# A change to a kernel

A Trainium2 kernel in raw Bass. Each change is traced through the code before it is run; then its result is given, and at the end why.

## The inputs

From the reference program:

~~~python
D_MODEL = 1024
BATCH = 1
SEQ = 512
DEPTH = 2
N_MIXERS = 2
SSM_GROUP = 16
SSM_GROUPS = D_MODEL // SSM_GROUP
SSM_STATE = 64
CONV_WIDTH = 3
FFN_HIDDEN = ((8 * D_MODEL + 3 * 256 - 1) // (3 * 256)) * 256
N_SSM_LAYERS = (DEPTH + 1) // 2
N_CONV_LAYERS = DEPTH // 2
RMS_EPS = 1e-6
DT_MIN = 1e-3
DT_MAX = 1e-1
N_ATTN_LAYERS = (DEPTH + 1) // 2
N_HGRN_LAYERS = DEPTH // 2
ATTN_HEAD_DIM = 64
ATTN_HEADS = D_MODEL // ATTN_HEAD_DIM
DILATED_PATTERNS = ((128, 1), (512, 4), (2048, 16))
N_GROUPS = len(DILATED_PATTERNS)
ROPE_THETA = 10000.0
HGRN_EXPAND = 128
HGRN_HEADS = D_MODEL // HGRN_EXPAND
HGRN_DK = HGRN_EXPAND
HGRN_DV = D_MODEL // HGRN_HEADS
HGRN_CHUNK = 64
D_FF = 4 * D_MODEL
LN_EPS = 1e-5
DEEPNORM_ALPHA = (2 * DEPTH) ** 0.25
DEEPNORM_BETA = (8 * DEPTH) ** -0.25
F32 = jnp.float32
_drawn_inputs = setup_inputs
def setup_inputs(seed=0):
    out = dict(first_inputs(seed))
    for name, value in second_inputs(seed + 1).items():
        if name != "x":
            out[name + "_2"] = value
    return out
def setup_inputs(seed=0):
    import zlib
    import numpy as np
    out = dict(_drawn_inputs(seed))
    spreads = {}
    factors = {'norm1_g': 4.498,
     'norm2_g': 6.319,
     'b_ada': 2.91,
     'ssm_a_re': 64.0,
     'ssm_a_im': 47.384,
     'ssm_log_step': 55.64,
     'ssm_b_re': 64.0,
     'ssm_b_im': 64.0,
     'ssm_c_re': 64.0,
     'ssm_c_im': 64.0,
     'final_g': 2.819,
     'hgrn_norm_g_2': 24.077,
     'lb_logits_2': 8.0}
    for name, (base, spread) in spreads.items():
        noise = np.random.default_rng([zlib.crc32(name.encode()), seed]).standard_normal(out[name].shape)
        drawn = base * np.exp(spread * noise) if base else spread * noise
        out[name] = __import__('jax').numpy.asarray(drawn.astype(out[name].dtype))
    for name, factor in factors.items():
        out[name] = (out[name] * factor).astype(out[name].dtype)
    return out
~~~

## The kernel

This version passes the check below. Parts that the changes do not touch are left out, as marked.

~~~python
import itertools
import math
from contextlib import ExitStack
import numpy as np
from concourse import mybir
from concourse.alu_op_type import AluOpType as ALU
F32 = mybir.dt.float32
F32R = mybir.dt.float32r
BF16 = mybir.dt.bfloat16
I32 = mybir.dt.int32
ACT = mybir.ActivationFunctionType
AX = mybir.AxisListType
P = 128
D = 1024
T = 512
KT = D // P
HALF = 4 * 512
# ... lines 18 to 24 left out
N_ADA = 24
N_ADA_PE = 8
ADA2 = [8, 12, 13, 9, 14, 15, 10, 11, 16, 17, 18, 19] + list(range(20, 2 * N_ADA))
ADA2_END = (3, 7, 10, 12)
NEG = -1.0e30
KEY0 = (0, 0, 32, 64)
P_SSM = 0
P_FFN_A = P_SSM + 4
# ... lines 33 to 49 left out
HB = ((6, 0), (6, 0), (6, 4), (6, 4))
# ... lines 51 to 61 left out
    before = 0 if n == 1 else 10 + 12 * (n - 2)
# ... lines 63 to 67 left out
    before = 0 if n == 1 else 8 + 10 * (n - 2)
# ... lines 69 to 85 left out
def build(nc, xT, xU, cT, cC, adap, adaw, bada, norms, s5a, s5bc, s5d, wstream, convw, lnp, hgn, lbl,
          rot, masks, hmask, consts, jsel, gsel, out):
    with ExitStack() as ctx:
        masks = masks.bitcast(BF16)
        def sem(name):
            return ctx.enter_context(nc.semaphore(name))
        def sb(name, shape, dt=F32, c=ctx):
            return c.enter_context(nc.sbuf_tensor(name, shape, dt))
        X = sb("X", [P, KT, T])
        cst = sb("cst", [P, 3 * P + 4])
        ident, ones_d, ones_h = cst[:, 0:P], cst[:, P:2 * P], cst[:, 2 * P:3 * P]
        MODS = sb("MODS", [P, 96])
# ... lines 98 to 106 left out
        land = ExitStack()
        ada_land = [sb("ada_land" + str(i), [P, HALF], c=land) for i in range(4)]
        land.close()
        over = ExitStack()
# ... lines 111 to 114 left out
        over.close()
        Gh = sb("Gh", [P, KT, T], F32R)
        Gl = sb("Gl", [P, KT, T], F32R)
        raw = sb("raw", [P, 2, HALF])
        PS = ctx.enter_context(nc.psum_tensor("PS", [P, 8, 512], F32))
        s5 = ExitStack()
# ... lines 121 to 136 left out
        arow = sb("arow", [P, T], c=s5)
        PH = sb("PH", [P, 7, 32], c=s5)
        SH = sb("SH", [P, 7, 32], c=s5)
        ct = sb("ct", [P, 2 * T], c=s5)
        GS = sb("GS", [P, P + 8], c=s5)
        ABg = sb("ABg", [P, 8, 16], c=s5)
        prm = sb("prm", [P, 24, 32], c=s5)
        yv = sb("yv", [P, T], c=s5)
        pad2 = sb("pad2", [P, 256], c=s5)
        CS = sb("CS", [P, 2, 32, NC_S5], c=s5)
        AP_ = sb("AP_", [P, 2, 9, 32], c=s5)
        QP = sb("QP", [P, 2, 8, 32], c=s5)
        nid = sb("nid", [P, P], F32R, c=s5)
        FT = sb("FT", [P, 2, 4, P], c=s5)
        KPX = sb("KPX", [48, 8 * 240], c=s5)
        KP = KPX[0:16, :].rearrange("p (g n) -> p g n", g=8)
        SD = KPX[32:48, 0:8 * P].rearrange("p (t n) -> p t n", t=8)
        MT = sb("MT", [P, 2, 8, P], c=s5)
        JS = MT[0:1, 0, :, :]
        U_s = sb("U_s", [P, 4, 8, NC_S5], c=s5)
        rt = sb("rt", [P, 2, 4 * NC_S5], c=s5)
# ... lines 158 to 163 stand in the diff
        Wh = sb("Wh", [P, 2, 2 * HALF], F32R, c=ws)
        Wl = sb("Wl", [P, 2, 2 * HALF], F32R, c=ws)
        ws.close()
        WhA, WlA, QKb = [], [], []
        for w, name in ((WhA, "WhA"), (WlA, "WlA")):
            for s in range(2):
                w.append(sb(name + str(s), [P, 8 * 384], F32R))
                QKb.append(sb(name + "_QK" + str(s), [P, 2, T]))
        tmp = sb("tmp", [P, 4, T])
        nv = sb("nv", [P, 3, T])
        mu = sb("mu", [P, T])
        SQA = nv[:, 1, :]
        at = ExitStack()
        ROT = tmp[:, 2:4, :]
        MK = sb("MK", [P, 4, 512], BF16, c=at)
        QK = sb("QK", [P, 6, T], c=at)
        V0 = sb("V0", [P, 6, P], c=at)
        V12 = sb("V12", [P, 4, 2 * P], c=at)
        QKT = ([QKb[x // 2][:, x % 2, :] for x in range(6)], [QK[:, x, :] for x in range(6)])
        swp = (mu, Rn)
        Pr = (nv[:, 0, :], sq[:, 0, :])
# ... lines 185 to 188 left out
        at.close()
        hg = ExitStack()
# ... lines 191 to 202 left out
        Hv = (nv[:, 0, :], nv[:, 2, :])
        Hln = (nv[:, 1, :], HS0)
        Hr = (Rn, HS1)
        Hon = tmp[:, 3, :]
        HV = sb("HV", [P, 4, 256], c=hg)
        SS = sb("SS", [P, 7, P], c=hg)
        hg.close()
        cv = ExitStack()
        CVb = sb("CVb", [P, 2 + T], c=cv)
        adab = sb("adab", [P, 2, HALF], c=cv)
        c_act2 = sb("c_act2", [P, D], c=cv)
        bada2 = sb("bada2", [P, 80], c=cv)
        cv.close()
        consts_in = sem("consts_in")
        s5a_in, bc_in, c_in, cst_in = sem("s5a_in"), sem("bc_in"), sem("c_in"), sem("cst_in")
        land_in = [sem("land_in" + str(i)) for i in range(4)]
        ada_pe, rho_done = sem("ada_pe"), sem("rho_done")
        x_in, js_in = sem("x_in"), sem("js_in")
        xu_in, xu2_in = sem("xu_in"), sem("xu2_in")
        late_in = sem("late_in")
# ... lines 223 to 228 stand in the diff
        free_act = sem("free_act")
        free_dve = sem("free_dve")
        out_done = sem("out_done")
        v_ord = sem("v_ord")
        a_ord = sem("a_ord")
        nm_x = sem("nm_x")
        nm_sq = sem("nm_sq")
        nm_sa = sem("nm_sa")
        nm_mm = sem("nm_mm")
        nm_xs = sem("nm_xs")
        nm_mean = sem("nm_mean")
        nm_v = sem("nm_v")
        nm_r0 = sem("nm_r0")
        nm_t = sem("nm_t")
        nm_h = sem("nm_h")
        nm_l = sem("nm_l")
        nm_xb = sem("nm_xb")
        nm_m2, nm_ctr, nm_y = sem("nm_m2"), sem("nm_ctr"), sem("nm_y")
        acc_half = sem("acc_half")
        class Order:
            def __init__(self, eng, s):
                self.eng, self.s, self.n = eng, s, 0
            def step(self, ins):
                ins.then_inc(self.s, 1)
# ... lines 253 to 255 left out
            def link(self, ins):
                self.step(ins)
                self.sync()
        s5_s = {n: sem("s5_" + n) for n in (
            "mods", "cact", "ab", "sel", "rn", "ru", "abu", "tab", "e", "f", "tr", "ftc", "kx", "kz", "kc", "mt", "inc",
            "xin", "ie", "inter", "yi", "y", "gh", "lm", "gl", "pw", "tabi", "nid", "xu", "u", "f0", "f1", "row", "col", "bb", "dbl", "qpp", "prm_a", "prm_v", "rot1")}
# ... lines 262 to 287 left out
        def w_part(w, wa, p, h, n):
            if P_ATTN <= p < P_ATTNO:
                return wa[p % 2][:, h * n:(h + 1) * n]
            return w[:, p % 2, h * HALF:h * HALF + n]
        def w_high(p, h, n):
            return w_part(Wh, WhA, p, h, n)
# ... lines 294 to 297 left out
        hg_s = {n: sem("hg_" + n) for n in (
# ... lines 299 to 324 left out
            "gl")}
# ... lines 326 to 345 left out
        HID = {"A": 0, "CV": 22, "B": 30, "C": 52, "D": 84}
        @block.sync
        def _(sp):
# ... lines 349 to 353 left out
            for a in range(2):
                sp.dma_start(raw[:, a, :], adap[a]).then_inc(raw_in[a], 16)
# ... lines 356 to 358 left out
            for dst, src in ((NRM[:, :, :], norms), (bada_s[:, :], bada[:, 0:48]), (SD, s5d), (GS[:, :], gsel)):
                sp.dma_start(dst, src).then_inc(consts_in, 16)
            for a in range(6, N_ADA_PE):
                sp.wait_ge(ada_pe, a - 5)
                sp.dma_start(raw[:, a % 2, :], adap[a]).then_inc(raw_in[a % 2], 16)
            sp.dma_start(XU[:, 0:16, :], xU[:, 0:16, :]).then_inc(xu_in, 16)
            sp.dma_start(XU[:, 16:64, :], xU[:, 16:64, :]).then_inc(xu2_in, 16)
            for dst, src in ((LNP[:, :, :], lnp), (CW[:, :, :], convw), (HG[:, :], hgn), (LB[:, 0:2, :], lbl)):
                sp.dma_start(dst, src).then_inc(late_in, 16)
            def load(p, widths):
                for h in range(2):
                    if isinstance(p, int) and p == 0:
                        sp.wait_ge(ada_pe, N_ADA_PE - 1 + h)
                    else:
                        sp.wait_ge(split_l, 2 * p - 1 + h)
                    sp.dma_start(raw[:, h, 0:widths[h]], wstream[p][:, h * HALF:h * HALF + widths[h]]).then_inc(raw_in[h], 16)
# ... lines 375 to 397 left out
            for dst, src in ((ROT[:, :, :], rot[:, :, :]), (MK[:, :, :], masks[:, :, :])):
                sp.dma_start(dst, src).then_inc(late_in, 16)
# ... lines 400 to 402 left out
            for dst, src in ((HM[:, :, :], hmask[:, 0:4 * P].rearrange("p (r k) -> p r k", r=4)), (RST[:, :], hmask[:, 4 * P:4 * P + T])):
                sp.dma_start(dst, src).then_inc(late_in, 16)
# ... lines 405 to 418 left out
        def _(pe):
# ... lines 420 to 443 left out
            for k in range(N_ADA_PE):
                if k == N_ADA_PE - 3:
# ... lines 446 to 454 left out
                else:
                    pe.wait_ge(raw_in[k % 2], 16 if k < 2 else 32)
                    w = raw[:, k % 2, :]
# ... lines 458 to 464 left out
            def s5_transposes(t, c):
# ... lines 466 to 470 left out
                last.then_inc(s5_s["tr"], 1)
            def s5_lags(t):
# ... lines 473 to 488 left out
                last.then_inc(s5_s["kx"], 1)
# ... lines 490 to 518 left out
            def s5_back(t):
                pe.wait_ge(s5_s["yi"], t + 1)
                if t:
                    pe.wait_ge(s5_s["gl"], t)
# ... lines 523 to 529 left out
            def ssm_first(k):
                pe.wait_ge(s5_s["gl"], k + 1)
                for m in range(4):
                    c0 = (k // 4) * HALF + (k % 4) * 512 + m * P
# ... lines 534 to 539 left out
            for t in range(KT):
                b = t % 2
                pe.wait_ge(s5_s["xin"], t + 1)
# ... lines 543 to 551 left out
                last.then_inc(s5_s["ie"], 1)
# ... lines 553 to 581 left out
            def product(p, s, kt, nt, xh, xl, by_k=False, ready=None, lead=4):
                wait_pair(p)
                w = nt * P
                def one(k, m):
                    if ready is not None and m == 0:
                        ready(k)
                    c0 = (k // 4) * HALF + (k % 4) * w + m * P
# ... lines 589 to 605 left out
            def first_product(p, nt, n, lead):
                wait_pair(p)
                s, w = p % 2, nt * P
                def one(k, m, c):
                    c0 = (k // 4) * HALF + (k % 4) * w + m * P
# ... lines 611 to 662 left out
            def last_product(p, n, kt):
                wait_pair(p)
                s = p % 2
                for h in range(2):
                    c = half(h)
                    for i, m in enumerate((0, 2, 1, 3) if n == 1 else range(4)):
                        o = half_tile(p, h, i)
                        for k in range(kt):
                            c0 = (k // 4) * HALF + (k % 4) * 512 + m * P
# ... lines 672 to 680 left out
            for j in range(1, 3):
                product(P_SSM + j, j % 2, KT, 4, Gh, Gl)
            last_product(P_SSM + 3, 1, KT)
            swiglu(P_FFN_A, 1, "A")
# ... lines 685 to 754 left out
            def scores(un, r):
                if r == 0:
                    pe.wait_ge(at_s["qk"], 6 * (un + 1))
                    if un == 0:
                        pe.wait_ge(late_in, 16 * 6)
# ... lines 760 to 852 left out
            def out_part(m, k):
                c0 = (k // 4) * HALF + (k % 4) * 512 + m * P
# ... lines 855 to 877 left out
            def hg_tile(part, m, bank, ks, inc=0):
                p, w, c = part
                s = p % 2
                for k in ks:
                    c0 = (k // 4) * HALF + (k % 4) * w + c + m * P
# ... lines 883 to 888 left out
            def hg_values(part, r, bank, inc=0, ks=range(KT)):
# ... lines 890 to 893 left out
                for k in ks:
                    c0 = (k // 4) * HALF + (k % 4) * w + c
# ... lines 896 to 1001 left out
            def hg_out_part(m, k):
                c0 = (k // 4) * HALF + (k % 4) * 512 + m * P
# ... lines 1004 to 1007 left out
            def out_fill(i):
                if i == 0:
                    pe.wait_ge(split_l, 2 * P_HGRNO + 2)
                    pe.wait_ge(hg_s["sf"], 4 * 4)
                    pe.wait_ge(hg_s["gl"], 6)
# ... lines 1013 to 1020 left out
            for k in (6, 7):
                pe.wait_ge(hg_s["gl"], k + 1)
# ... lines 1023 to 1027 left out
            sq_relu(P_FFN_D, 7, "D")
# ... lines 1029 to 1040 left out
        def _(act):
            o = Order(act, a_ord)
            A = nc.scalar.activation
            def squares(n, ks, h=None):
                c = slice(0, T) if h is None else half(h)
                for k in ks:
# ... lines 1047 to 1054 left out
                    A(SQA if n and k == 0 else sq[:, k % 2, c], X[:, k, c], ACT.Square).then_inc(nm_sq, 1)
            def rsqrt_estimate(n, h):
                c = half(h)
                act.wait_ge(nm_v, 1 + halves_done(n, h))
                o.link(A(nv[:, 1, c], nv[:, 2, c], ACT.Ln))
                A(Rn[:, c], nv[:, 1, c], ACT.Exp, scale=-0.5).then_inc(nm_r0, 1)
            def split(p, widths):
                s = p % 2
                for h in range(2):
                    act.wait_ge(raw_in[h], 16 * (2 + p + 1))
                    if h == 0 and p >= 2:
                        act.wait_ge(acc_ready, 4 * (p - 1))
                    nc.scalar.copy(w_high(p, h, widths[h]), raw[:, h, 0:widths[h]]).then_inc(split_h, 1)
            def split_half(p, h):
                act.wait_ge(raw_in[h], 16 * (2 + p + 1))
# ... lines 1070 to 1074 left out
                nc.scalar.copy(w_high(p, h, w), raw[:, h, 0:w]).then_inc(split_h, 1)
            SECOND = {2: P_CONV + 1, 5: P_FFN_C + 1, 7: P_FFN_D + 1}
            def ahead(p):
                if p + 1 in SECOND.values():
                    split_half(p + 1, 1)
                elif p + 1 < N_PAIRS:
                    split(p + 1, half_width(p + 1))
            def normed(n, h, ks, shift):
                c = half(h)
                for k in ks:
                    act.wait_ge(nm_t, normed_done(n, k, h))
                    if shift is None:
                        nc.scalar.copy(class_half(Hh[:, k, :], h), X[:, k, c].rearrange("p (n r) -> p n r", r=4)).then_inc(nm_h, 1)
                        continue
                    t = tmp[:, k % 4, c]
                    if n == 8:
                        if h and k >= 4:
                            t = centred(0)[:, k - 4, :]
                        A(X[:, k, c], t, ACT.Identity, bias=shift(k), scale=LNP[:, 6, k:k + 1]).then_inc(nm_l, 1)
                        continue
                    A(Hh[:, k, c], t, ACT.Identity, bias=shift(k)).then_inc(nm_h, 1)
                    if n in LN_INDEX:
                        A(X[:, k, c], t, ACT.Identity, bias=shift(k)).then_inc(nm_xb, 1)
            def norm(n, shift=None):
                nc.scalar.preload_act_table_set("natural_log_exp_and_others")
# ... lines 1100 to 1114 left out
                else:
                    normed(n, 0, (6, 7), shift)
                    if n == 8:
                        act.wait_ge(nm_mean, 2 * LN_INDEX[8] + 2)
                        A(mu[:, half(1)], PS[:, norm_bank(8, 1) + 1, half(1)], ACT.Square).then_inc(nm_m2, 1)
# ... lines 1120 to 1126 left out
            A(csb[:, :, :], cs[:, :].rearrange("p (k o) -> p k o", o=1).broadcast_to([P, KT, 32]), ACT.Silu).then_inc(s5_s["cact"], 1)
# ... lines 1128 to 1131 left out
            A(PS[:, 0, 0:224], PH[:, :, :].rearrange("p k i -> p (k i)"), ACT.Sin).then_inc(s5_s["prm_a"], 1)
            A(SH[:, :, :], PH[:, :, :], ACT.Sin, scale=0.5).then_inc(s5_s["prm_a"], 1)
            nc.scalar.preload_act_table_set("natural_log_exp_and_others")
            squares(0, range(2, KT))
            act.wait_ge(nm_v, 1)
            o.link(A(yv[:, :], PS[:, 7, :], ACT.Ln))
            o.link(A(PS[:, 5, :], yv[:, :], ACT.Exp, scale=-0.5))
            A(yv[:, :], PS[:, 5, :], ACT.Square).then_inc(nm_r0, 1)
            act.wait_ge(s5_s["prm_v"], 2)
            nc.scalar.copy(RHO[:, :, 1:], prm[:, 12, :].rearrange("p (i o) -> p i o", o=1).broadcast_to([P, 32, NC_S5 - 1])).then_inc(rho_done, 1)
            act.wait_ge(cst_in, 16)
            nc.scalar.mul(nid[:, :], ident, -1.0).then_inc(s5_s["nid"], 1)
            act.wait_ge(ada_pe, N_ADA_PE)
            nc.scalar.copy(arow[:, :], PS[:, 3, :]).then_inc(s5_s["row"], 1)
            def s5_ft(t, c):
                if t and c == 0:
                    act.wait_ge(s5_s["inc"], t)
                act.wait_ge(s5_s["tr"], 2 * t + c + 1)
                nc.scalar.copy(FT[:, c, :, :].rearrange("p i s -> p (i s)"), PS[:, 1, :]).then_inc(s5_s["ftc"], 1)
            def s5_bb(t):
                if t >= 2:
                    act.wait_ge(s5_s["kx"], t - 1)
                nc.scalar.copy(Bb[:, t % 2].rearrange("p c (i h) -> p c i h", i=4), Ft[:, t % 2, :, :, 0, :])
                nc.scalar.copy(Et[:, t % 2, :, 0, :, :], BC[:, 2:4, 4 * t:4 * t + 4, :]).then_inc(s5_s["bb"], 1)
            def s5_k(t):
                act.wait_ge(s5_s["kx"], t + 1)
                if t:
                    act.wait_ge(s5_s["mt"], 16 * CL * t)
                nc.scalar.copy(KP[:, :, 112:240], PS[0:16, 2:4, :].rearrange("p b (i n) -> p (b i) n", i=4)).then_inc(s5_s["kc"], 1)
            def s5_uu(t):
                if t == 0:
                    act.wait_ge(s5_s["abu"], 1)
                act.wait_ge(s5_s["xu"], t + 1)
                for i in range(4):
                    for g in (i, 4 + i):
                        A(U_s[:, t % 4, g, :], U_s[:, t % 4, g, :], ACT.Identity, scale=AB_U[:, g, t:t + 1], bias=AB_U[:, g, 8 + t:9 + t]).then_inc(s5_s["u"], 1)
            def s5_yi(t):
                act.wait_ge(s5_s["inter"], t + 1)
                if t:
                    act.wait_ge(s5_s["y"], t)
                nc.scalar.copy(Yi[:, :, :, :].rearrange("p j g h -> p g j h"),
                               PS[:, 5, :].rearrange("p (g j h) -> p g j h", g=4, j=8)).then_inc(s5_s["yi"], 1)
            def s5_gelu(t):
                act.wait_ge(s5_s["y"], t + 1)
                o.link(A(PS[:, 7, :], PS[:, 7, :], ACT.Gelu_apprx_tanh))
                nc.scalar.copy(Gh[:, t, :], PS[:, 7, :]).then_inc(s5_s["gh"], 1)
            def s5_gl(t):
                act.wait_ge(s5_s["lm"], t + 1)
                nc.scalar.copy(Gl[:, t, :], PS[:, 7, :]).then_inc(s5_s["gl"], 1)
# ... lines 1181 to 1186 stand in the diff
            s5_uu(0)
            s5_bb(0)
            act.wait_ge(s5_s["dbl"], 1)
            nc.scalar.copy(QPP[:, :, :, :], QP[:, :, :, 8:32]).then_inc(s5_s["qpp"], 1)
            s5_uu(1)
            s5_ft(1, 0)
            s5_k(0)
            s5_ft(1, 1)
            s5_bb(1)
            for t in range(KT):
                if t + 2 < KT:
                    s5_uu(t + 2)
                if t:
                    s5_gl(t - 1)
                if t == KT - 2:
# ... lines 1202 to 1212 stand in the diff
                    s5_bb(t + 2)
            s5_gl(KT - 1)
# ... lines 1215 to 1225 stand in the diff
                        act.wait_ge(hid_f, 2 * (j - 1) + m + 1)
                    if j < 3:
                        act.wait_ge(acc_ready, 4 * p + 3 + m)
                        A(tmp[:, m, :], PS[:, 4 * (p % 2) + 2 + m, :], ACT.Sigmoid).then_inc(hid_t, 1)
                    else:
                        act.wait_ge(acc_half, m + 1)
                        A(tmp[:, m, half(0)], half_tile(p, 0, 2 * m + 1), ACT.Sigmoid).then_inc(hid_t, 1)
                if j < 3:
                    act.wait_ge(hid_t, 2 * j + 2)
                    act.sem_inc(free_act, 1)
            def gate_half1(m):
                p = P_SSM + 3
                act.wait_ge(acc_ready, 4 * p + 2 * m + 2)
                A(tmp[:, m, half(1)], half_tile(p, 1, 2 * m + 1), ACT.Sigmoid).then_inc(hid_t, 1)
            def shift1(k):
                return MODS[:, 24 + k:25 + k]
            nc.scalar.preload_act_table_set("natural_log_exp_and_others")
            squares(1, (6, 7), 0)
            act.wait_ge(s5_s["mods"], 1)
            rsqrt_estimate(1, 0)
# ... lines 1246 to 1252 left out
            nc.scalar.preload_act_table_set("natural_log_exp_and_others")
# ... lines 1254 to 1261 left out
            def up_pair(p, func, g0, nt):
                ahead(p)
                for m in range(nt):
# ... lines 1265 to 1268 left out
                    A(tmp[:, t % 4, :], PS[:, 4 * (p % 2) + m, :], func).then_inc(hid_t, 1)
                hc[0] += nt
                act_free(hc[0])
                for m in range(nt):
                    t = hc[1] + m
                    act.wait_ge(hid_f, 10 + t + 1)
                    nc.scalar.copy(Gh[:, g0 + m, :], tmp[:, t % 4, :]).then_inc(hid_h, 1)
                hc[1] += nt
            def down_pair(p):
                ahead(p)
                act.sem_inc(free_act, 1)
            def swiglu(p0):
                p = p0
                for tiles in DFF_CHUNKS0:
                    for j in range(tiles // 2):
                        up_pair(p, ACT.Silu, 2 * j, 2)
# ... lines 1285 to 1289 left out
            norm(2, lambda k: MODS[:, 48 + k:49 + k])
            for j in range(8):
                p = P_CONV + j
                t = hc[1]
                ahead(p)
                act.wait_ge(acc_ready, 4 * p + 2)
                act.wait_ge(hid_l, t)
                A(tmp[:, 2, :], PS[:, 4 * (p % 2) + 1, :], ACT.Identity).then_inc(hid_t, 1)
# ... lines 1298 to 1300 left out
                nc.scalar.copy(Gh[:, j, :], tmp[:, 3, :]).then_inc(hid_h, 1)
                hc[1] += 1
                if j == 3:
                    act.wait_ge(lb_diff, 1)
                    o.link(A(LB[:, 3, :], LB[:, 2, :], ACT.Sigmoid, scale=-1.0))
                    A(LB[:, 2, :], LB[:, 2, :], ACT.Sigmoid).then_inc(lb_done, 1)
            for j in range(2):
                down_pair(P_CONVO + j)
            norm(3, lambda k: MODS[:, 72 + k:73 + k])
            swiglu(P_FFN_B)
            norm(4)
            def attn_swap(un, i):
# ... lines 1313 to 1316 left out
                for a in range(4):
                    ins = nc.scalar.copy(swp[i % 2][32 * a:32 * a + 32, :], PS[32 * (a ^ 1):32 * (a ^ 1) + 32, attn_bank(un, i), :])
                ins.then_inc(at_s["swap"], 1)
            def attn_exp(un, r):
                for h in range(2):
                    act.wait_ge(at_s["max"], 8 * un + 2 * r + h + 1)
                    j = 2 * (r % 2) + h
                    A(Pr[h][:, :], Pr[h][:, :], ACT.Exp, bias=sm[:, 0, j:j + 1], scale=-1.0, accum_out=sm[:, 1, j:j + 1]).then_inc(at_s["p"], 1)
            def attn_pt(un, r):
                for h in range(2):
                    act.wait_ge(at_s["pt"], 8 * un + 2 * r + h + 1)
                    if un == 7:
                        act.wait_ge(at_s["o"], 7 + r)
                        nc.scalar.copy(PT7[h], PS[:, 4 + h, :]).then_inc(at_s["ptc"], 1)
# ... lines 1331 to 1333 left out
                    for part, c in ((PT0, 0), (PTX, 256)):
                        ins = nc.scalar.copy(part[h][:, :, r * P:(r + 1) * P], PS[:, 6 + h, c:c + 256].rearrange("p (x n) -> p x n", x=2))
                    ins.then_inc(at_s["ptc"], 1)
            def attn_v0t(un):
# ... lines 1338 to 1340 left out
                for f in range(2):
                    nc.scalar.copy(by_block(V0T, f), by_class2(PS[:, attn_bank(un, 6), :], f)).then_inc(at_s["v0t"], 1)
            def attn_v12(un, i):
# ... lines 1344 to 1346 left out
                nc.scalar.copy(V12[:, 2 * i - 14:2 * i - 12, :].rearrange("p r e -> p (r e)"), PS[:, attn_bank(un, i), :]).then_inc(at_s["v"], 1)
            def attn_v0(un):
                for i, lo, hi in ((9, 0, 4), (10, 4, 6)):
                    act.wait_ge(at_s["v0x"], 2 * un + i - 8)
                    nc.scalar.copy(V0[:, lo:hi, :].rearrange("p j e -> p (j e)"), PS[:, attn_bank(un, i), 0:(hi - lo) * P]).then_inc(at_s["v0"], 1)
# ... lines 1352 to 1395 left out
            def hg_gates(un):
                fp, qp, vp = (x[0] for x in hgrn_parts(un))
                if un:
                    act.wait_ge(hg_s["gl"], 2 * un)
                for h in range(2):
                    act.wait_ge(acc_ready, 4 * fp + 1 + h)
                    A(Hf[h][:, :], PS[:, h, :], ACT.Sigmoid).then_inc(hg_s["sf"], 1)
                    A(Hemb[h][:, :], PS[:, h, :], ACT.Sigmoid, scale=-1.0).then_inc(hg_s["sf"], 1)
                if un < 3:
                    split_next(P_HGRN + 3 * un + 2)
                nc.scalar.preload_act_table_set("natural_log_exp_and_others")
                for h in range(2):
                    act.wait_ge(hg_s["f"], 2 * un + h + 1)
                    A(Hf[h][:, :], Hf[h][:, :], ACT.Ln).then_inc(hg_s["ln"], 1)
                for h in range(2):
                    g = 2 * un + h
                    act.wait_ge(hg_s["b"], g + 1)
                    A(Heb[h][:, :], Hb[h][:, :], ACT.Exp).then_inc(hg_s["ex"], 1)
                    act.wait_ge(hg_s["k1"], g + 1)
                    A(Hemb[h][:, :], Hb[h][:, :], ACT.Exp, scale=-1.0).then_inc(hg_s["ex"], 1)
                    act.wait_ge(hg_s["bd"], g + 1)
                    A(Hf[h][:, :], Hf[h][:, :], ACT.Exp).then_inc(hg_s["ex"], 1)
# ... lines 1418 to 1420 left out
                for h in range(2):
                    act.wait_ge(acc_ready, 4 * qp + HG_Q_ACC[un] + 1 + h)
                    A(Hb[h][:, :], PS[:, 2 + h, :], ACT.Sigmoid).then_inc(hg_s["sg"], 1)
# ... lines 1424 to 1426 left out
            def hg_copy_values(un):
# ... lines 1428 to 1432 left out
                nc.scalar.copy(HV[:, :, :], PS[:, bank:bank + 2, :].rearrange("p b (r e) -> p (b r) e", r=2)).then_inc(hg_s["v"], 1)
            def hg_core(un, p2, p3):
                for h in range(2):
# ... lines 1436 to 1438 left out
                    nc.scalar.copy(HkT[h][:, :], PS[:, HB[un][h] + 1, :]).then_inc(hg_s["ktc"], 1)
                split_next(p2)
                def normed_head(h):
                    g = 2 * un + h
                    act.wait_ge(hg_s["v2"], g + 1)
                    o.link(A(Hln[h][:, :], Hv[h][:, :], ACT.Ln))
                    A(Hr[h][:, :], Hln[h][:, :], ACT.Exp, scale=-0.5).then_inc(hg_s["r0"], 1)
                def cast_head(h):
                    g = 2 * un + h
                    act.wait_ge(hg_s["on"], g + 1)
                    nc.scalar.copy(Gh[:, g, :], Hon[:, :]).then_inc(hg_s["gh"], 1)
                for h in range(2):
                    g = 2 * un + h
                    act.wait_ge(hg_s["o"], g + 1)
                    A(sq[:, h, :], PS[:, HO[un][h], :], ACT.Square).then_inc(hg_s["sq"], 1)
                    nc.scalar.copy(Hkd[h][:, :], PS[:, HO[un][h], :]).then_inc(hg_s["oc"], 1)
                    if h == 0 and p3 is not None:
                        split_half(p3, 0)
                    elif h == 0:
                        nc.scalar.preload_act_table_set("natural_log_exp_and_others")
# ... lines 1459 to 1461 left out
                if p3 is not None:
                    nc.scalar.preload_act_table_set("natural_log_exp_and_others")
# ... lines 1464 to 1483 left out
        def _(dve):
            o = Order(dve, v_ord)
            V_ = nc.vector
            TT, TS, STT = V_.tensor_tensor, V_.tensor_scalar, V_.scalar_tensor_tensor
            link, step, sync = o.link, o.step, o.sync
            def low(p, widths):
                s = p % 2
                for h in range(2):
                    dve.wait_ge(split_h, 2 * p + h + 1)
                    w = w_high(p, h, widths[h]).bitcast(F32)
                    TT(w_low(p, h, widths[h]), raw[:, h, 0:widths[h]], w, ALU.subtract).then_inc(split_l, 1)
            def low_half(p, h):
                dve.wait_ge(split_h, 2 * p + h + 1)
                w = half_width(p)[h]
                TT(w_low(p, h, w), raw[:, h, 0:w], w_high(p, h, w).bitcast(F32), ALU.subtract).then_inc(split_l, 1)
            def ahead(p):
                if p + 1 < N_PAIRS:
                    low(p + 1, half_width(p + 1))
# ... lines 1502 to 1622 left out
            def s5_f1(t):
# ... lines 1624 to 1629 left out
                if t >= 2:
                    dve.wait_ge(s5_s["tr"], 2 * t - 2)
# ... lines 1632 to 1636 left out
            def s5_states(t):
# ... lines 1638 to 1655 left out
                if t:
                    dve.wait_ge(s5_s["ie"], t)
# ... lines 1658 to 1661 left out
                dve.sem_inc(s5_s["xin"], 1)
# ... lines 1663 to 1679 left out
               GS[:, P:].rearrange("p (g o) -> p g o", o=1).broadcast_to([P, 8, 16]), ALU.mult).then_inc(s5_s["ab"], 1)
            double(5, 16, 32, products=False)
            dve.wait_ge(s5_s["sel"], 1)
            V_.tensor_copy(AB_U[:, :, :].rearrange("p g a -> p (g a)"), PS[:, 5, P:2 * P]).then_inc(s5_s["abu"], 1)
            sync()
            s5_f1(1)
            s5_uu(1)
            dve.wait_ge(s5_s["xu"], 2)
            dve.sem_inc(s5_s["dbl"], 1)
            dve.wait_ge(rho_done, 1)
            s5_states(0)
            dve.wait_ge(s5_s["qpp"], 1)
            s5_uu(2)
            for t in range(KT):
                if t + 3 < KT:
                    s5_f0(t + 3)
                if t + 2 < KT:
                    s5_f1(t + 2)
                if t + 3 < KT:
                    s5_uu(t + 3)
                if t + 1 < KT:
# ... lines 1701 to 1710 stand in the diff
                        step(ins)
            def add_square(n, k, h=0):
                f = first_halved(n)
                c = slice(0, T) if k < f else half(h)
                dve.wait_ge(nm_sq, squares_done(n, k, h))
                if k > 1:
                    dve.wait_ge(nm_sa, square_adds_done(n, k - 1, h))
# ... lines 1718 to 1735 stand in the diff
                elif j:
                    add_square(1, 2 * j - 2)
                    add_square(1, 2 * j - 1)
                if j == 3:
                    low_half(P_FFN_A, 0)
                    break
                for m in range(2):
                    t = 2 * j + m
                    dve.wait_ge(hid_t, t + 1)
                    v = PS[:, 4 * (p % 2) + m, :]
                    STT(tmp[:, 2 + m, :], v, MODS[:, 16 + t:17 + t], tmp[:, m, :], ALU.mult, ALU.mult).then_inc(hid_f, 1)
                    dve.wait_ge(hid_f, t + 1)
                    TT(X[:, t, :], X[:, t, :], tmp[:, 2 + m, :], ALU.add).then_inc(nm_x, 1)
                dve.sem_inc(free_dve, 1)
            def gated_tile(m, h):
                p, t, c = P_SSM + 3, 6 + m, half(h)
                dve.wait_ge(hid_t, 6 + 2 * h + m + 1)
                STT(tmp[:, 2 + m, c], half_tile(p, h, 2 * m), MODS[:, 16 + t:17 + t], tmp[:, m, c], ALU.mult, ALU.mult).then_inc(hid_f, 1)
                dve.wait_ge(hid_f, 6 + 2 * h + m + 1)
                TT(X[:, t, c], X[:, t, c], tmp[:, 2 + m, c], ALU.add).then_inc(nm_x, 1)
            NORM = {
                1: (lambda k: AM[:, 1, k:k + 1], lambda k: MODS[:, 24 + k:25 + k], RMS_EPS),
                2: (lambda k: AM[:, 2, k:k + 1], lambda k: MODS[:, 48 + k:49 + k], RMS_EPS),
                3: (lambda k: AM[:, 3, k:k + 1], lambda k: MODS[:, 72 + k:73 + k], RMS_EPS),
# ... lines 1760 to 1808 left out
            def last_half():
# ... lines 1810 to 1819 left out
                for i in range(2):
                    dve.wait_ge(nm_ctr, i + 1)
                    ins = TT(centred(i), centred(i), twice(Rn[:, c]), ALU.mult)
                    if i == 0:
                        ins.then_inc(nm_t, 2)
                    else:
                        link(ins)
# ... lines 1827 to 1864 left out
            def last_down(p, n, add):
                ln = LN_INDEX.get(n)
                def tiles(k, h):
# ... lines 1868 to 1879 left out
                    if ln is not None:
                        for x in (k, k + 1) if k == 4 or h == 0 else (k,):
                            dve.wait_ge(nm_x, tiles_done(n, x, h))
                            sync()
                            ins = TT(nv[:, 0, c], nv[:, 0, c], X[:, x, c], ALU.add)
                            if n == 8 and h == 1 and x == KT - 2:
                                link(ins)
                                STT(nv[:, 0, c], nv[:, 0, c], -1.0, X[:, KT - 1, c], ALU.mult, ALU.subtract).then_inc(nm_xs, 1)
                            elif x < KT - 1 - h:
                                step(ins)
                            else:
                                ins.then_inc(nm_xs, 1)
# ... lines 1892 to 1898 left out
                ahead(p)
# ... lines 1900 to 1928 left out
            def up_swiglu(p, g0):
                ahead(p)
# ... lines 1931 to 1941 left out
            def down(p, m0, add, final=None, ln=False, fetch=True):
                if fetch:
                    ahead(p)
                for m in range(4):
                    dve.wait_ge(acc_ready, 4 * p + m + 1)
                    ins = add(m0 + m, PS[:, 4 * (p % 2) + m, :], slice(0, T))
                    if final is None:
                        step(ins)
                        continue
                    ins.then_inc(nm_x, 1)
                    k = m0 + m
                    if ln and k:
                        dve.wait_ge(nm_x, tiles_done(final, k, 0))
                        sync()
                        step(TT(nv[:, 0, :], X[:, 0, :] if k == 1 else nv[:, 0, :], X[:, k, :], ALU.add))
                if final is None:
                    sync()
                else:
                    dve.wait_ge(nm_x, tiles_done(final, m0 + 3, 0))
                dve.sem_inc(free_dve, 1)
            def gated(g2):
                return lambda k, ps, c: STT(X[:, k, c], ps, MODS[:, g2 + k:g2 + k + 1], X[:, k, c], ALU.mult, ALU.add)
            def swiglu(p0, g2, n):
                p = p0
                for tiles in DFF_CHUNKS0:
                    for j in range(tiles // 2):
                        up_swiglu(p, 2 * j)
                        if P_FFN_A <= p < P_FFN_A + 14:
                            ada2(12 + 2 * (p - P_FFN_A))
# ... lines 1971 to 1976 stand in the diff
                        if tiles == DFF_CHUNKS0[2] and d == 1:
                            if n == 2:
                                dve.wait_ge(ada2_used, len(ADA2))
                                link(TT(MODS[:, 48:96], MODS[:, 48:96], bada2[:, 32:80], ALU.add))
                                for i, c0 in ((2, 56), (3, 80)):
                                    link(STT(AM[:, i, :], MODS[:, c0:c0 + 8], 1.0, NRM[:, i, :], ALU.add, ALU.mult))
                                dve.sem_inc(s5_s["mods"], 1)
                            last_down(p, n, gated2(g2))
                        else:
                            down(p, 4 * d, gated(g2), n if tiles == DFF_CHUNKS0[2] else None)
                        if P_FFN_A <= p < P_FFN_A + 14:
                            ada2(12 + 2 * (p - P_FFN_A))
                            ada2(12 + 2 * (p - P_FFN_A) + 1)
                        p += 1
            def gated2(g2):
                def add(k, ps, c):
                    for m in range(2):
                        STT(X[:, k + m, c], ps[:, m, :], MODS[:, g2 + k + m:g2 + k + m + 1], X[:, k + m, c], ALU.mult, ALU.add).then_inc(nm_x, 1)
                return add
            def deepnorm(first, n_xb=0):
# ... lines 1997 to 2013 left out
            def sq_relu(p0, n):
                for ci in range(4):
                    for j in range(2):
                        p = p0 + 4 * ci + j
                        ahead(p)
# ... lines 2019 to 2033 left out
            dve.wait_ge(late_in, 16 * 4)
            TT(LB[:, 2, :], LB[:, 1, :], LB[:, 0, :], ALU.subtract).then_inc(lb_diff, 1)
            link(V_.memset(CVb[:, 0:2], 0.0))
            for j in range(8):
# ... lines 2038 to 2040 left out
                ahead(p)
# ... lines 2042 to 2057 left out
            dve.wait_ge(late_in, 16 * 6)
            def attn_rot(un, i):
# ... lines 2060 to 2067 left out
                if i == 1:
                    for f in range(2):
                        ins = TT(by_block(QKT[un % 2][1], f), by_class2(tmp[:, 0, :], f), by_class2(tmp[:, 1, :], f), ALU.add)
                        if f == 0:
                            step(ins)
                    ins.then_inc(at_s["qk"], 1)
# ... lines 2074 to 2088 left out
            def attn_out(un, lo=0, hi=4, bank=6):
# ... lines 2090 to 2093 left out
                ins = TT(Gl[:, un, :].rearrange("p (n r) -> p r n", r=4)[:, lo:hi, :], src, high.bitcast(F32), ALU.subtract)
                if hi == 4:
                    ins.then_inc(at_s["otl"], 1)
                else:
                    link(ins)
# ... lines 2099 to 2124 left out
            dve.wait_ge(late_in, 16 * 8)
# ... lines 2126 to 2159 left out
            def hg_states(un, h):
# ... lines 2161 to 2165 left out
                for c in range(1, 7):
                    ins = STT(SS[:, c, :], SS[:, c - 1, :], Heb[h][:, 64 * c + 63:64 * c + 64], PS[:, HB[un][h] + c % 2, (c // 2) * P:(c // 2) * P + P],
                              ALU.mult, ALU.add)
                    if c < 6:
                        link(ins)
                    else:
                        ins.then_inc(hg_s["st"], 1)
# ... lines 2173 to 2184 left out
            def hg_low(un, h):
                g = 2 * un + h
                dve.wait_ge(hg_s["gh"], g + 1)
                TT(Gl[:, g, :], Hon[:, :], Gh[:, g, :].bitcast(F32), ALU.subtract).then_inc(hg_s["gl"], 1)
                dve.wait_ge(hg_s["gl"], g + 1)
# ... lines 2190 to 2229 left out
        def _(pool):
            g_ = nc.gpsimd
            n = [0]
            def link(ins):
                ins.then_inc(pord, 1)
                n[0] += 1
                pool.wait_ge(pord, n[0])
            pord = sem("pool_ord")
            TTg = g_.tensor_tensor
            def step(ins):
                ins.then_inc(pord, 1)
# ... lines 2241 to 2258 left out
            g_.memset(KP[:, :, 0:112], 0.0).then_inc(s5_s["kz"], 1)
# ... lines 2260 to 2280 left out
            def s5_f(t):
# ... lines 2282 to 2289 left out
                if t >= 2:
                    pool.wait_ge(s5_s["tr"], 2 * t - 2)
                    pool.wait_ge(s5_s["bb"], t - 1)
                TTg(Ft[:, b, 0], ftmp[:, 0] if t < 3 else FG[:, t % 2], ftmp[:, 1], ALU.subtract).then_inc(s5_s["f"], 1)
            def s5_e(t):
                b, i0 = t % 2, 4 * t
                def coef(c):
                    return AP_[:, c, 1:, i0:i0 + 4].rearrange("p j (i o) -> p j i o", o=1).broadcast_to([P, 8, 4, 16])
                def mat(m):
                    return m[:, i0:i0 + 4, :].rearrange("p (o i) h -> p o i h", o=1).broadcast_to([P, 8, 4, 16])
                cr, ci = BC[:, 2], BC[:, 3]
                if t:
                    pool.wait_ge(s5_s["e"], t)
                link(TTg(etmp[:, 0], coef(0), mat(cr), ALU.mult))
                link(TTg(etmp[:, 1], coef(1), mat(ci), ALU.mult))
                if t >= 2:
                    pool.wait_ge(s5_s["kx"], t - 1)
                    pool.wait_ge(s5_s["ie"], t - 1)
                link(TTg(Et[:, b, 0, 1:], etmp[:, 0], etmp[:, 1], ALU.subtract))
                link(TTg(etmp[:, 0], coef(0), mat(ci), ALU.mult))
                link(TTg(etmp[:, 1], coef(1), mat(cr), ALU.mult))
                TTg(Et[:, b, 1, 1:], etmp[:, 0], etmp[:, 1], ALU.add).then_inc(s5_s["e"], 1)
            pool.wait_ge(bc_in, 16)
            s5_f(0)
            for t in range(KT):
# ... lines 2315 to 2331 stand in the diff
           ffn_w_up_2, ffn_w_down_2):
    f = np.float32
    def col(v):
        v = np.asarray(v).reshape(*np.shape(v)[:-1], KT, P)
        return np.ascontiguousarray(np.moveaxis(v, -1, 0))
    x = np.asarray(x)[0]
    a = {}
    a["xT"] = np.ascontiguousarray(x.T.reshape(KT, P, T).transpose(1, 0, 2))
    a["xU"] = np.ascontiguousarray(x.reshape(NC_S5, CL, 64, 16)[:, ::-1].transpose(1, 3, 2, 0).reshape(P, 64, NC_S5))
    a["cT"] = np.ascontiguousarray(np.broadcast_to(np.asarray(c), (P, D)))
    a["cC"] = np.ascontiguousarray(np.asarray(c).reshape(KT, P).T)
    a["adap"] = np.ascontiguousarray(np.asarray(w_ada)[0][:, 0:HALF].reshape(KT, P, HALF))
    wa1 = np.asarray(w_ada).transpose(0, 2, 1).reshape(2 * N_ADA, 2, P, D).transpose(0, 2, 1, 3).reshape(2 * N_ADA, P, HALF)
    a["adaw"] = np.ascontiguousarray(wa1[N_ADA_PE:])
    a["bada"] = np.ascontiguousarray(np.asarray(b_ada).reshape(96, P).T)
    n1, n2 = np.asarray(norm1_g), np.asarray(norm2_g)
    a["norms"] = col(np.stack([n1[0], n2[0], n1[1], n2[1], np.asarray(final_g)]))
    def states(v):
        v = np.asarray(v)
        v = v.reshape(8, 2, 4, 64, *v.shape[2:])
        v = np.moveaxis(v, (1, 3), (0, 1))
# ... lines 2353 to 2361 left out
    def add(w):
# ... lines 2363 to 2365 left out
        blk = np.zeros((P, 2, HALF), f)
        blk[:, 0, :4 * n] = w[:, 0:4].reshape(P, -1)
        blk[:, 1, :(k - 4) * n] = w[:, 4:].reshape(P, -1)
        pairs.append(blk.reshape(P, 2 * HALF))
    wo = np.asarray(ssm_w_out)[0]
    for j in range(4):
        add(np.concatenate([wo[:, 256 * j:256 * j + 256], wo[:, D + 256 * j:D + 256 * j + 256]], 1))
# ... lines 2373 to 2382 left out
    wc = np.asarray(conv_w_in)[0].reshape(D, 3, 8, P)
    for j in range(8):
        add(wc[:, :, j].reshape(D, 384))
# ... lines 2386 to 2388 left out
    wa = np.asarray(attn_w_in_2)[0].reshape(D, 3, 3, 8, P)
# ... lines 2390 to 2402 left out
    wh = np.asarray(hgrn_w_in_2)[0].reshape(D, 3, 4, 256)
# ... lines 2404 to 2444 left out
    a["consts"] = np.concatenate([np.eye(P, dtype=f), np.full((P, P), 1.0 / D, f), np.full((P, P), 1.0 / P, f)], 1)
# ... lines 2446 to 2453 left out
NAMES = ["xT", "xU", "cT", "cC", "adap", "adaw", "bada", "norms", "s5a", "s5bc", "s5d", "wstream", "convw", "lnp", "hgn", "lbl",
         "rot", "masks", "hmask", "consts", "jsel", "gsel"]
def kernel(**inputs):
# ... lines 2457 to 2469 left out
    return np.ascontiguousarray(y.transpose(1, 0, 2).reshape(D, T).T).reshape(1, T, D)
~~~

## The check

Each version is built for the chip and then run in the instruction-level simulator with its race detector on. The run must end, and the outputs must be finite and agree with the reference within bounds. A version can fail by a data race, a semaphore race, a deadlock, NaN or inf, wrong values, a read of memory that it has not written, or a refusal by the build. The simulator fills memory that was never written with NaN and refuses most reads of bytes that still belong to an earlier tile.

## Change 1, to the kernel above

~~~diff
--- before.py
+++ after.py
@@ -158,6 +158,12 @@
         Xin = sb("Xin", [P, 2, 4, NC_S5 + 1], c=s5)
         Yi = sb("Yi", [P, 8, 4, 16], c=s5)
         s5.close()
+        ov = ExitStack()
+        c_act1 = sb("c_act1", [P, D], c=ov)
+        bada1 = sb("bada1", [P, 24], c=ov)
+        sb("ov_skip", [P, KT * T - D - 24], c=ov)
+        adah = sb("adah", [P, 2, HALF], c=ov)
+        ov.close()
         Hh = sb("Hh", [P, KT, T], F32R)
         Hl = sb("Hl", [P, KT, T], F32R)
         ws = ExitStack()
@@ -223,6 +229,7 @@
         raw_in = [sem("raw_in0"), sem("raw_in1")]
         ada2_in = [sem("ada2_in0"), sem("ada2_in1")]
         ada2_used, c2_in, c2_act = sem("ada2_used"), sem("c2_in"), sem("c2_act")
+        c1_in, c2_copy = sem("c1_in"), sem("c2_copy")
         split_h = sem("split_h")
         split_l = sem("split_l")
         acc_ready = sem("acc_ready")
@@ -1181,6 +1188,13 @@
             def split_first(h):
                 act.wait_ge(raw_in[h], 16 * 3)
                 nc.scalar.copy(w_high(0, h, HALF), raw[:, h, :]).then_inc(split_h, 1)
+            def cast_second(h):
+                if h == 0:
+                    act.wait_ge(s5_s["xin"], KT)
+                    act.wait_ge(s5_s["e"], KT)
+                    act.wait_ge(s5_s["f"], KT)
+                act.wait_ge(raw_in[h], 16 * 4)
+                nc.scalar.copy(w_high(P_SSM + 1, h, HALF), raw[:, h, :]).then_inc(split_h, 1)
             act.wait_ge(bc_in, 16)
             s5_ft(0, 0)
             s5_ft(0, 1)
@@ -1202,11 +1216,18 @@
                     split_first(0)
                 if t + 1 < KT:
                     s5_k(t + 1)
+                if t == KT - 1:
+                    act.wait_ge(c1_in, 16 * 2)
+                    A(c_act1[:, :], c_act1[:, :], ACT.Silu).then_inc(c2_act, 1)
+                    nc.scalar.preload_act_table_set("gelu_apprx_tanh_and_others")
+                    cast_second(0)
                 s5_yi(t)
                 if t + 2 < KT:
                     s5_ft(t + 2, 0)
                 if t == KT - 2:
                     split_first(1)
+                if t == KT - 1:
+                    cast_second(1)
                 s5_gelu(t)
                 if t + 2 < KT:
                     s5_ft(t + 2, 1)
@@ -1215,11 +1236,8 @@
             act.wait_ge(s5_s["gl"], KT)
             for j in range(4):
                 p = P_SSM + j
-                ahead(p)
-                if j == 0:
-                    act.wait_ge(c2_in, 32)
-                    A(c_act2[:, :], c_act2[:, :], ACT.Silu).then_inc(c2_act, 1)
                 if j:
+                    ahead(p)
                     squares(1, range(2 * j - 2, 2 * j))
                 for m in range(2):
                     if j:
@@ -1701,10 +1719,12 @@
                     s5_states(t + 1)
             def ada2(a):
                 dve.wait_ge(ada2_in[a % 2], 16 * (a // 2 + 1))
+                if a == ADA2_END[3]:
+                    dve.wait_ge(c2_copy, 1)
                 for m in range(2):
-                    w = adab[:, a % 2, m * D:(m + 1) * D]
+                    w = (adah if a < ADA2_END[3] else adab)[:, a % 2, m * D:(m + 1) * D]
                     x = 2 * ADA2[a] + m
-                    ins = STT(w, w, 1.0, c_act2[:, :], ALU.mult, ALU.mult, accum_out=MODS[:, x:x + 1])
+                    ins = STT(w, w, 1.0, (c_act1 if a < ADA2_END[3] else c_act2)[:, :], ALU.mult, ALU.mult, accum_out=MODS[:, x:x + 1])
                     if m:
                         ins.then_inc(ada2_used, 1)
                     else:
@@ -1718,18 +1738,22 @@
                 TT(SQA[:, c], SQA[:, c], sq[:, k % 2, c], ALU.add).then_inc(nm_sa, 1)
             for j in range(4):
                 p = P_SSM + j
+                if j == 0:
+                    dve.wait_ge(late_in, 16 * 4)
+                    dve.wait_ge(c1_in, 16 * 2)
+                    dve.wait_ge(c2_act, 1)
+                    ada2(0)
+                    ada2(1)
                 if j < 3:
                     ahead(p)
-                if j == 0:
-                    dve.wait_ge(late_in, 16 * 4)
-                    dve.wait_ge(c2_act, 1)
-                for a in range(ADA2_END[j - 1] if j else 0, ADA2_END[j]):
+                for a in range(ADA2_END[j - 1] if j else 2, ADA2_END[j]):
                     ada2(a)
                 dve.wait_ge(ada2_used, ADA2_END[j])
-                link(TT(MODS[:, 16 + 2 * j:18 + 2 * j], MODS[:, 16 + 2 * j:18 + 2 * j], bada2[:, 2 * j:2 * j + 2], ALU.add))
+                link(TT(MODS[:, 16 + 2 * j:18 + 2 * j], MODS[:, 16 + 2 * j:18 + 2 * j], bada1[:, 2 * j:2 * j + 2], ALU.add))
                 if j == 3:
-                    link(TT(MODS[:, 24:40], MODS[:, 24:40], bada2[:, 8:24], ALU.add))
+                    link(TT(MODS[:, 24:40], MODS[:, 24:40], bada1[:, 8:24], ALU.add))
                     link(STT(AM[:, 1, :], MODS[:, 32:40], 1.0, NRM[:, 1, :], ALU.add, ALU.mult))
+                    dve.wait_ge(c2_copy, 1)
                     dve.sem_inc(s5_s["mods"], 1)
                 if j == 1:
                     add_square(1, 1)
@@ -1971,6 +1995,7 @@
                             ada2(12 + 2 * (p - P_FFN_A) + 1)
                         if p == P_FFN_A + 1:
                             dve.wait_ge(ada2_used, 16)
+                            dve.wait_ge(c2_in, 16)
                             link(TT(MODS[:, 40:48], MODS[:, 40:48], bada2[:, 24:32], ALU.add))
                         p += 1
                     for d in range(2):
@@ -2315,17 +2340,28 @@
                 if t + 1 < KT:
                     s5_f(t + 1)
                 s5_e(t)
-            for h in range(2):
+            def first_low(h):
                 pool.wait_ge(split_h, h + 1)
                 TTg(w_low(0, h, HALF), raw[:, h, :], w_high(0, h, HALF).bitcast(F32), ALU.subtract).then_inc(split_l, 1)
-            pool.wait_ge(s5_s["gl"], KT)
-            pool.wait_ge(s5_s["y"], KT)
-            pool.dma_start(c_act2[:, :], cT).then_inc(c2_in, 16)
-            pool.dma_start(bada2[:, :], bada[:, 16:96]).then_inc(c2_in, 16)
-            for a in range(len(ADA2)):
-                if a >= 2:
-                    pool.wait_ge(ada2_used, a - 1)
-                pool.dma_start(adab[:, a % 2, :], adaw[ADA2[a] - N_ADA_PE]).then_inc(ada2_in[a % 2], 16)
+            first_low(0)
+            pool.wait_ge(s5_s["ie"], KT)
+            pool.wait_ge(s5_s["kx"], KT)
+            pool.wait_ge(s5_s["tr"], 2 * KT)
+            pool.wait_ge(s5_s["u"], 8 * KT)
+            pool.dma_start(c_act1[:, :], cT).then_inc(c1_in, 16)
+            pool.dma_start(bada1[:, :], bada[:, 16:40]).then_inc(c1_in, 16)
+            for a in range(2):
+                pool.dma_start(adah[:, a, :], adaw[ADA2[a] - N_ADA_PE]).then_inc(ada2_in[a], 16)
+            first_low(1)
+            for a in range(2, len(ADA2)):
+                pool.wait_ge(ada2_used, a - 1)
+                if a == 6:
+                    pool.wait_ge(s5_s["gl"], KT)
+                    pool.wait_ge(s5_s["y"], KT)
+                    pool.wait_ge(c2_act, 1)
+                    g_.tensor_copy(c_act2[:, :], c_act1[:, :]).then_inc(c2_copy, 1)
+                    pool.dma_start(bada2[:, :], bada[:, 16:96]).then_inc(c2_in, 16)
+                pool.dma_start((adah if a < ADA2_END[3] else adab)[:, a % 2, :], adaw[ADA2[a] - N_ADA_PE]).then_inc(ada2_in[a % 2], 16)
 def layout(x, c, norm1_g, norm2_g, w_ada, b_ada, ssm_a_re, ssm_a_im, ssm_log_step, ssm_b_re, ssm_b_im, ssm_c_re, ssm_c_im,
            ssm_d, ssm_w_out, conv_w_in, conv_w, conv_w_out, w_ffn_in, w_ffn_out, final_g, attn_w_in_2, attn_w_out_2,
            hgrn_w_in_2, hgrn_w_out_2, hgrn_norm_g_2, lb_logits_2, ln_mix_g_2, ln_mix_b_2, ln_ffn_g_2, ln_ffn_b_2,
~~~

### Trace

1. Hunks in order.
 - Allocation: `ov` places `c_act1` (1024 floats), `bada1` (24), `ov_skip` and `adah` (4096) where s5 stood, before `Hh`/`Hl`.
 - Semaphores `c1_in` and `c2_copy` are new.
 - ACT gains `cast_second(h)`, which writes `Wh` slot 1 and increments `split_h`.
 - The ACT loop at t = 7 waits `c1_in`, runs Silu on `c_act1`, preloads the gelu set, and calls `cast_second(0)` and `cast_second(1)`.
 - ACT j loop: `ahead(0)` and the old Silu go.
 - DVE `ada2` picks `adah`/`c_act1` for a < 12, else `adab`/`c_act2`.
 - DVE j loop runs `ada2(0)` and `ada2(1)` before `ahead`, reads `bada1`, and waits `c2_copy` before `mods`.
 - DVE waits `c2_in` 16 at P_FFN_A + 1.
 - Pool: `first_low(0)`, four waits, early DMAs, `first_low(1)`, then a loop with a copy at a = 6.

2. Addresses of `ov`. `ov_skip` is 8*512 - 1024 - 24 = 3048 floats, so `adah` begins at 1024 + 24 + 3048 = 4096 floats. `Hh` is 4096 floats, so `c_act1` and `bada1` lie in `Hh`, and `adah` fills `Hl` exactly. All of it is under s5 space, and peak space does not grow.

3. Who next writes `Hh`/`Hl`? ACT writes `Hh` in `normed(1, ...)`, after `act.wait_ge(s5_s["mods"], 1)`. DVE increments `mods` after `ada2_used` 12, both `bada1` adds and `dve.wait_ge(c2_copy, 1)`. So every read of `c_act1` (ACT, DVE, Pool copy), `bada1` and `adah` is over by then. DMAs into `adah` end at a = 11, and DVE waited for each. The `Hl` writer is in omitted lines; a low part needs the high part first, so it comes later.

4. Which s5 data lies under the early DMAs? Lines 121 to 136 hold the first s5 buffers and are omitted. The names used but not printed as allocated are of the kind `Ft`, `Et`, `Bb`, `BC`, `ftmp`, `etmp`, `RHO`. Their last readers can be checked.
 - `Ft` is read by PE transposes, covered by `tr` 16, and by ACT's `s5_bb`, covered by `kx` 8.
 - `Et` and `Bb` are read by PE, covered by `kx` 8 and `ie` 8.
 - `RHO` belongs to the states, whose `xin` 8 precedes `ie` 8.
 - `etmp`/`ftmp` are Pool or DVE work that finishes before `e`, `f` and `tr`.
 - `AB_U` is read by ACT before `u` 64.
 - `Yi`, `U_s`, `MT` and `FT` come late in s5. From `arow` to `pad2` alone is 3784 floats and `CS` adds 4096, so `FT` begins at 9096 floats past the omitted block, beyond the 8192 floats of `ov`.
 The four waits match.

5. `cast_second` writes `Wh` slot 1, floats 12288 to 16384 from the s5 base. Could it strike `MT`, `U_s` or `Yi`, still live at t = 7? `MT` begins 12040 past the omitted block. That block holds at least `Ft` (about 2048), `Et` (2*2*9*64 = 2304) and `BC` (2048), if all are in it, so `MT` would start above 16384. `FT` would start near 15500 with only those three, but ACT has already passed `kx` 8 through `s5_k(7)`, and `RHO`, `etmp` and `ftmp` would push it further up. Remaining owners (`CS`, `prm`, temporaries) end with the awaited `xin`, `e`, `f`. `ie` 8 is also implied, through `c1_in`. The exact map is unseen.

6. Deadlock at ACT t = 7? ACT waits `c1_in` 32 before `s5_yi(7)`. Pool issues those DMAs after `split_h` 1, `ie` 8, `kx` 8, `tr` 16 and `u` 64. `split_first(0)` belongs to an earlier position; `u` 64 comes from `s5_uu(7)` at t = 5; `tr` 16 was awaited in `s5_ft(7, 1)` at t = 5; `kx` 8 in `s5_k(7)` at t = 6. `ie` 8 needs `xin` 8 (DVE, trip 6). PE work before it may need `yi` 7 and `gl` up to 7; ACT gives `yi` 7 at t = 6 and calls `s5_gl(6)` before the new wait. Nothing needed comes after that wait in ACT's order.

7. Deadlock at `cast_second(1)`? It needs `raw_in[1]` 64. Count: two `adap` loads per half give 32, `load(0)` 48, `load(1)` 64. `load(1)` h = 1 waits `split_l` 2, from `first_low(1)`, which needs `split_h` 2 from `split_first(1)` at t = 6. Pool's four DMAs before it are only issued. One question stays: PE's `ssm_first` for k of 4 or more needs the second half, now produced after `ie` 8. If PE asked for it before its trip-7 `ie`, the cycle would close. Lines 543 to 581 are omitted, but those four product tiles need banks that the s5 stages use until late, so a later place is likely.

8. Order on `split_l`. Could DVE's `low(1)` h = 0 supply the 2 that belongs to Pool's `first_low(1)`? DVE must leave the KT loop first. `s5_gl(7)` waits `lm` 8, a subtraction in PSUM that Pool cannot do, so DVE does it after `gh` 8. ACT raises `gh` 8 in `s5_gelu(7)`, behind `cast_second(1)`, which itself rests on the second Pool increment. So 3 and 4 follow 1 and 2. `split_h` counts 1, 2, 3, 4 in ACT order, and `low(1)` waits 3 and 4.

9. `low(1)` writes `Wl` slot 1 over late s5 buffers. DVE has passed `gh` 8, hence `y` 8, so PE's reads of `MT` and `U_s` are finished. `ahead(0)` on ACT was only `split(1)`; j = 1 still does `split(2)` with its `acc_ready` wait.

10. Ada ring. a = 2 waits `ada2_used` 1, meaning a = 0 is consumed; a = 11 waits 10; a = 12 waits 11 and goes to `adab` slot 0, first use. `ada2_in[a % 2]` targets 16*(a//2+1): 16 for a = 0, 112 for a = 12. Each slot's next DMA follows the previous one's consumption, so no two share a semaphore in flight, which is what the Trainium skill's DMA page on completion by 16 warns about.

11. The a = 6 block. Pool waits `gl` 8, `y` 8 and `c2_act`, then copies `c_act1` to `c_act2`, SBUF to SBUF on GpSimd, legal. The old DMAs into this region had the same `gl` and `y` guards. `ada2(12)` waits `c2_copy`. `bada2` has one DMA, `c2_in` 16, awaited before `bada2[:, 24:32]`; columns 32:80 come later. `bada1` holds `bada` 16:40, so slices 0:8 and 8:24 have the same meaning as before.

12. Engine neighbours. Silu runs in place after both `c1_in` DMAs; gelu is preloaded again before `s5_gelu(7)`. `STT` has `adah` and `c_act1`, both from partition 0, so no quadrant mismatch. `c1_in` 32 counts both DMAs fully.

13. Weighing. No fault follows from the printed lines. The riskiest new access is the early DMA into `adah` over live s5 space, closed by `pool.wait_ge(s5_s["ie"], KT)` with `kx`, `tr` and `u`. Remaining risk is an unseen overlay neighbour (a race) or PE asking for the second half early (a hang). The forecast is a pass.

Verdict before the run: it passes the check (chance of passing: 80 in 100).

### Result

The version failed with a semaphore race.

~~~text
SemaphoreRace: DVE (I-19152) increments semaphore 126:split_l from 2 to 3 and is not ordered after SP (I-23292)'s wait for it >= 2, which can be met by Pool (I-23192) (incremented it to 2) and also by this update: on hardware the wait may pass after either.
~~~

## Trying a fix

SP's wait for 2 on `split_l` is `load(1)` at h = 1. It is meant to count Pool's `first_low(0)` and `first_low(1)`; the 2 to 3 update is DVE's `low(1)` at h = 0. Step 8 assumes that DVE first passes `gh` 8, but DVE's printed loop calls no such stage; PE likely makes `lm`. Afterwards DVE needs the first two `adah` DMAs, `c1_in`, `c2_act` and `split_h` 3. `cast_second(0)`, new here, supplies the last before `cast_second(1)`, and its `raw_in[0]` 64 rests on `split_l` 1 only. Pool issues those DMAs before `first_low(1)`. So `first_low(0)` plus DVE could release the reload of `raw[:, 1, :]`. DVE must follow Pool's second increment; a wait before `ahead(0)` supplies this and keeps the early casts.

~~~diff
--- before.py
+++ after.py
@@ -1745,4 +1745,5 @@
                     ada2(0)
                     ada2(1)
+                    dve.wait_ge(split_l, 2)
                 if j < 3:
                     ahead(p)
~~~

DVE's third increment now follows both Pool increments that SP's wait counts, so it can no longer stand in for one. Pool's `first_low(1)` needs nothing from DVE after `s5_states(7)`, so no cycle closes. No memory is added. Step 9 also leaned on `gh` 8: `low(1)` may still write `Wl` slot 1 before `y` 8. From the printed sizes `CS` likely lies there, finished by then. A hidden overlay race is the main remaining risk; a pass is more likely. Chance of passing: 77 in 100.

The patched version passed the check.

The pass confirms that DVE's wait for `split_l` 2 removes the reported race, and that no deadlock hides behind it; the patched version was not run on a chip. It cures the fault. Given up is only the possible overlap of DVE's `low(1)` with Pool's `first_low(1)`; all of the change stays. That PE makes `lm` and where `CS` lies remain guesses at left-out lines.

## Why change 1 failed

By the rule for a wait for at least a count, an uncounted increment is safe when ordered after the wait or after the increments that it counted. For DVE's third increment the change supplied neither; the patch supplies the second.

In the earlier kernel count 3 came after `act.wait_ge(s5_s["gl"], KT)`; likely PE had by then used Pool's second low half (its wait is unprinted).

On a chip the count names no incrementer: DVE first would let SP overwrite `raw[:, 1]` under Pool's reading. Timing makes that improbable (not run), but the code permits it.

The trace in hindsight. Step 8 asked exactly the right question and closed it wrongly: "a subtraction in PSUM that Pool cannot do, so DVE does it after `gh` 8". DVE was assumed without considering PE. Its clause that `cast_second(1)` "itself rests on the second Pool increment" is false too: SP's wait for 2 can be met by Pool's first increment and DVE's.

The last `s5_states(t + 1)` call in DVE's printed loop is at t = 6. ACT prepares `nid` as the identity times -1 in F32R, which points to PE subtracting `Gh` by matmul.

Step 8's last sentence, that `low(1)` waits 3 and 4, was true. The sentence before it, "So 3 and 4 follow 1 and 2", is false, and so is step 13's "No fault follows from the printed lines".

Step 9 reuses the false premise: no printed wait made DVE pass `gh` 8 or `y` 8 first. The patched version does not add that order either, since Pool runs `first_low(1)` before its own waits for `gl` and `y`, and it ran without a reported race there.

To carry over. When a change moves a producer earlier and two engines increment one counting semaphore, follow the later engine's printed waits back to the waiter of each lower count, or to the increments that this waiter counts; do not infer which engine does an unprinted step from exclusion of one other.
